# A change to a kernel

A Trainium2 kernel in raw Bass. Each change is traced through the code before it is run; then its result is given, and at the end why.

## The inputs

From the reference program:

~~~python
D_MODEL = 1024
BATCH = 1
SEQ = 1024
DEPTH = 1
N_MIXERS = 2
MLA_HEADS = 16
Q_LORA = 384
KV_LORA = 256
QK_NOPE = 64
QK_ROPE = 32
V_HEAD = 64
ROPE_THETA = 10000.0
Q_BLOCK = 128
MLA_IN = Q_LORA + KV_LORA + QK_ROPE
POOL_WINDOWS = (2, 4, 8, 16)
POOL_GROUPS = len(POOL_WINDOWS)
POOL_GROUP_DIM = D_MODEL // POOL_GROUPS
MOE_GROUPS = 4
EXPERTS_PER_GROUP = 8
N_EXPERTS = MOE_GROUPS * EXPERTS_PER_GROUP
MOE_TOP_K = 2
EXPERT_FF = D_MODEL // 4
DN_ALPHA = (2.0 * DEPTH) ** 0.25
DN_BETA = (8.0 * DEPTH) ** -0.25
LN_EPS = 1e-5
RMS_EPS = 1e-6
N_MLA_LAYERS = (DEPTH + N_MIXERS - 1) // N_MIXERS
N_POOL_LAYERS = DEPTH // N_MIXERS
kernel_name = 'hybrid_mla_pool_hmoe_deepnorm_adaln'
_drawn_inputs = setup_inputs
def setup_inputs(seed: int = 0) -> dict:
    key = jax.random.key(seed)
    ks = jax.random.split(key, 24)
    f32 = jnp.float32
    def nrm(k, shape, scale):
        return jax.random.normal(k, shape, f32) * scale
    offsets = jax.random.randint(ks[2], (BATCH, 1), 0, 1024, dtype=jnp.int32)
    positions = (offsets + jnp.arange(SEQ, dtype=jnp.int32)[None, :]).astype(jnp.int32)
    return {
        'x': nrm(ks[0], (BATCH, SEQ, D_MODEL), 1.0),
        'c': nrm(ks[1], (BATCH, D_MODEL), 1.0),
        'positions': positions,
        'w_mod': nrm(ks[3], (DEPTH, D_MODEL, 6 * D_MODEL), 0.5 * D_MODEL ** -0.5),
        'b_mod': nrm(ks[4], (DEPTH, 6 * D_MODEL), 0.01),
        'ln_g': 1.0 + nrm(ks[5], (DEPTH, 2, D_MODEL), 0.02),
        'ln_b': nrm(ks[6], (DEPTH, 2, D_MODEL), 0.01),
        'w_in': nrm(ks[7], (N_MLA_LAYERS, D_MODEL, MLA_IN), D_MODEL ** -0.5),
        'q_norm_g': 1.0 + nrm(ks[8], (N_MLA_LAYERS, Q_LORA), 0.02),
        'kv_norm_g': 1.0 + nrm(ks[9], (N_MLA_LAYERS, KV_LORA), 0.02),
        'w_uq': nrm(ks[10], (N_MLA_LAYERS, Q_LORA, MLA_HEADS * (QK_NOPE + QK_ROPE)), Q_LORA ** -0.5),
        'w_ukv': nrm(ks[11], (N_MLA_LAYERS, KV_LORA, MLA_HEADS * (QK_NOPE + V_HEAD)), KV_LORA ** -0.5),
        'w_o': nrm(ks[12], (N_MLA_LAYERS, MLA_HEADS * V_HEAD, D_MODEL), DN_BETA * (MLA_HEADS * V_HEAD) ** -0.5),
        'w_pool': nrm(ks[13], (N_POOL_LAYERS, POOL_GROUPS, POOL_GROUP_DIM, POOL_GROUP_DIM), DN_BETA * POOL_GROUP_DIM ** -0.5),
        'pool_scale': 1.0 + nrm(ks[14], (N_POOL_LAYERS, D_MODEL), 0.1),
        'w_group_router': nrm(ks[15], (DEPTH, D_MODEL, MOE_GROUPS), D_MODEL ** -0.5),
        'b_group_router': nrm(ks[16], (DEPTH, MOE_GROUPS), 0.01),
        'w_expert_router': nrm(ks[17], (DEPTH, D_MODEL, N_EXPERTS), D_MODEL ** -0.5),
        'b_expert_router': nrm(ks[18], (DEPTH, N_EXPERTS), 0.01),
        'w_gate': nrm(ks[19], (DEPTH, N_EXPERTS, D_MODEL, EXPERT_FF), D_MODEL ** -0.5),
        'w_up': nrm(ks[20], (DEPTH, N_EXPERTS, D_MODEL, EXPERT_FF), D_MODEL ** -0.5),
        'w_down': nrm(ks[21], (DEPTH, N_EXPERTS, EXPERT_FF, D_MODEL), DN_BETA * EXPERT_FF ** -0.5),
    }
def setup_inputs(seed=0):
    import zlib
    import numpy as np
    out = dict(_drawn_inputs(seed))
    spreads = {}
    factors = {'b_mod': 4.036,
     'ln_b': 3.02,
     'q_norm_g': 8.0,
     'kv_norm_g': 6.839,
     'b_group_router': 7.327,
     'b_expert_router': 5.462}
    for name, (base, spread) in spreads.items():
        noise = np.random.default_rng([zlib.crc32(name.encode()), seed]).standard_normal(out[name].shape)
        drawn = base * np.exp(spread * noise) if base else spread * noise
        out[name] = __import__('jax').numpy.asarray(drawn.astype(out[name].dtype))
    for name, factor in factors.items():
        out[name] = (out[name] * factor).astype(out[name].dtype)
    return out
~~~

## The kernel

This version passes the check below. Parts that the changes do not touch are left out, as marked.

~~~python
from contextlib import ExitStack
import numpy as np
import concourse.bass as bass
from concourse import mybir
F32, BF16, I32, U32 = mybir.dt.float32, mybir.dt.bfloat16, mybir.dt.int32, mybir.dt.uint32
ALU = mybir.AluOpType
ACT = mybir.ActivationFunctionType
AX = mybir.AxisListType
P = 128
D = 1024
S = 1024
T = S // P
KD = D // P
H = 16
QL, KVL, NOPE, ROPE, VH = 384, 256, 64, 32, 64
HR = ROPE // 2
ZW = QL + KVL + ROPE
QH = NOPE + ROPE
KVH = NOPE + VH
G, EPG = 4, 8
E = G * EPG
FF = 256
TOPK = 2
TILES_MAX = E + TOPK * S // P
LOOP_TABLE = TILES_MAX + 4
SCALE = float(QH) ** -0.5
# ... lines 27 to 35 left out
def build_trunk(nc, x, c, positions, w_mod, b_mod, ln_g, ln_b, w_in, q_norm_g, kv_norm_g, w_uq, w_ukv, w_o,
# ... lines 37 to 39 left out
    y_rows = nc.dram_tensor("y_rows", [TOPK * S, D], F32, kind="Internal").ap()
    ctx = ExitStack()
    with ctx:
        def sb(name, shape, dt=F32):
            return ctx.enter_context(nc.sbuf_tensor(name, shape, dt))
        def sem(name):
            return ctx.enter_context(nc.semaphore(name))
        PS = ctx.enter_context(nc.psum_tensor("banks", [P, 8, 512], F32))
        reg_x = sb("reg_x", [P, T * D])
        reg_h = sb("reg_h", [P, T * D])
        reg_mod = sb("reg_mod", [P, 6 * D])
        reg_up = sb("reg_up", [P, 3 * H * QH + 2 * H * KVH])
        reg_lat = sb("reg_lat", [P, 5 * D])
        reg_work = sb("reg_work", [P, 11264])
        x_tok = reg_x[:].rearrange("p (t d) -> p t d", t=T)
        wo_sb = reg_x[:].rearrange("p (k d) -> p k d", k=KD)
        hT = reg_h[:].rearrange("p (k s) -> p k s", k=KD)
        o_tok = reg_h[:].rearrange("p (t d) -> p t d", t=T)
        xa = o_tok
        acc = reg_mod[:]
        wuq_sb = reg_up[:, 0:3 * H * QH].rearrange("p (k n) -> p k n", k=3)
        wukv_sb = reg_up[:, 3 * H * QH:].rearrange("p (k n) -> p k n", k=2)
        qlatT = reg_lat[:, 0:3 * D].rearrange("p (k s) -> p k s", k=3)
        kvlatT = reg_lat[:, 3 * D:5 * D].rearrange("p (k s) -> p k s", k=2)
# ... lines 64 to 78 left out
        kT = [work(S) for _ in range(2)]
        qT = [work(S) for _ in range(2)]
        v_h = [work(T * VH).rearrange("p (t d) -> p t d", t=T) for _ in range(2)]
        k_h = work(T * NOPE).rearrange("p (t d) -> p t d", t=T)
        q_h = work(T * QH).rearrange("p (t d) -> p t d", t=T)
# ... lines 84 to 94 left out
        xg = [work(D) for _ in range(2)]
# ... lines 96 to 101 left out
        lng2, lnb2 = reg_lat[:, 0:D], reg_lat[:, D:2 * D]
        te_cmp = reg_lat[0:1, 2 * D:2 * D + LOOP_TABLE * E].rearrange("p (j e) -> p j e", e=E)
# ... lines 104 to 118 stand in the diff
        causal_bf = sb("causal_bf", [P, P], BF16)
        before_bf = sb("before_bf", [P, P], BF16)
        ones_bf = sb("ones_bf", [P, P], BF16)
        iota_row = sb("iota_row", [P, P])
        iota_tiles = sb("iota_tiles", [P, T])
        row_id = sb("row_id", [P, TOPK * T])
# ... lines 125 to 127 left out
        mod_cols = sb("mod_cols", [P, 2 * KD])
# ... lines 129 to 144 left out
        bn = sb("bn", [P, 2, 6])
# ... lines 146 to 148 left out
        shift = sb("shift", [P, T])
# ... lines 150 to 168 left out
        wts = sb("wts", [P, TOPK, T])
# ... lines 170 to 174 left out
        slot = sb("slot", [P, TOPK, T])
        row_f = sb("row_f", [P, LOOP_TABLE])
        pad = sb("pad", [P, LOOP_TABLE])
        slot_w = sb("slot_w", [P, LOOP_TABLE])
# ... lines 179 to 186 stand in the diff
        idx_now = [sb(f"idx_now{i}", [P, 1], U32) for i in range(2)]
        dst_now = [sb(f"dst_now{i}", [P, 1], U32) for i in range(2)]
# ... lines 189 to 195 stand in the diff
        ld_bmod = sem("ld_bmod")
        acc_zero = sem("acc_zero")
        ld_mod = [sem(f"ld_mod{i}") for i in range(MOD_BUFS)]
# ... lines 199 to 204 left out
        xT_out = sem("xT_out")
        cols_done = sem("cols_done")
        cols_out = sem("cols_out")
# ... lines 208 to 214 left out
        znT_out = sem("znT_out")
# ... lines 216 to 221 left out
        proj_out = sem("proj_out")
# ... lines 223 to 231 left out
        bc_done = sem("bc_done")
        bc_out = sem("bc_out")
        ld_ln = sem("ld_ln")
        ld_ln2 = sem("ld_ln2")
# ... lines 236 to 242 left out
        xa_done = sem("xa_done")
# ... lines 244 to 250 left out
        rt_exp = sem("rt_exp")
# ... lines 252 to 257 stand in the diff
        table_done = sem("table_done")
# ... lines 259 to 261 left out
        gathered = [sem(f"gathered{i}") for i in range(2)]
# ... lines 263 to 265 left out
        hid_done = sem("hid_done")
# ... lines 267 to 270 left out
        ye_done = sem("ye_done")
# ... lines 272 to 281 stand in the diff
        y_free = sem("y_free")
        shift_done = sem("shift_done")
        norm_done = sem("norm_done")
        scaled = sem("scaled")
        vec = sem("vec")
        pol = sem("pol")
# ... lines 288 to 293 stand in the diff
                sp.dma_start(c_col[:], c.rearrange("o (k p) -> p (o k)", p=P)).then_inc(ld_small, 16)
# ... lines 295 to 299 left out
            sp.dma_start(b_rt[:, 0:G], b_gr.broadcast_to([P, G])).then_inc(ld_small, 16)
            sp.dma_start(b_rt[:, G:], b_er.broadcast_to([P, E])).then_inc(ld_small, 16)
            x_t = x[0].rearrange("(t p) d -> p t d", p=P)
            wm = w_mod[0].rearrange("(k p) n -> p k n", p=P)
            def load_mod(n):
                if n >= MOD_BUFS:
                    sp.wait_ge(mod_done, n - MOD_BUFS + 1)
                sec, k = n // KD, n % KD
                sp.dma_start(mod_w[n % MOD_BUFS], wm[:, k, sec * 2 * D:(sec + 1) * 2 * D]).then_inc(ld_mod[n % MOD_BUFS], 16)
            for n in range(MOD_BUFS):
                load_mod(n)
            sp.wait_ge(acc_zero, 1)
            sp.dma_start(acc[0:1, :], b_mod).then_inc(ld_bmod, 16)
            for half in range(2):
                sp.dma_start(x_tok[:, half * 4:half * 4 + 4, :], x_t[:, half * 4:half * 4 + 4, :]).then_inc(ld_x, 16)
            for n in range(MOD_BUFS, KD):
                load_mod(n)
            sp.dma_start(win_sb, w_in[0].rearrange("(k p) n -> p k n", p=P)).then_inc(ld_win, 16)
            for n in range(KD, MOD_STEPS):
# ... lines 319 to 325 left out
            sp.dma_start(Ga, ln_g[0, 0:1, :].broadcast_to([P, D])).then_inc(ld_ln, 16)
            sp.dma_start(Ba, ln_b[0, 0:1, :].broadcast_to([P, D])).then_inc(ld_ln, 16)
            for t in range(T):
                if t >= 2:
                    sp.wait_ge(std_in, t - 1)
                sp.dma_start(xs[t % 2], x_t[:, t, :]).then_inc(ld_xs[t % 2], 16)
                if t >= 1:
                    sp.wait_ge(h2_done, t)
                    sp.dma_start(h2_rows[(t - 1) * P:t * P, :], h2[(t - 1) % 2]).then_inc(h2_stored[(t - 1) % 2], 16)
# ... lines 335 to 344 stand in the diff
                    sp.dma_start(wgu[b][:, :, at0:at0 + FF],
                                 w[0, bass.ds(e, 1)].rearrange("o (p k) n -> p (o k) n", p=P)).then_inc(ld_gu[b], 16)
# ... lines 347 to 403 stand in the diff
                    pe.wait_ge(z_out, t - 1)
                for lo, hi in ((0, 512), (512, ZW)):
                    for k in range(KD):
# ... lines 407 to 409 left out
            def zn_tile(t):
                pe.wait_ge(zn_done, t + 1)
                if t >= 1:
                    pe.wait_ge(znT_out, t)
                for j in range(5):
                    bank, off = (4, j) if j < 3 else (5, j - 3)
# ... lines 416 to 421 stand in the diff
                zn_tile(t)
            pe.wait_ge(krot_done, 1)
            for half in range(2):
                for t in range(4):
                    ins = nc.tensor.transpose(PS[0:ROPE, 6 + half, t * P:(t + 1) * P], k_rot[:, half * 4 + t, :], ident[:])
            ins.then_inc(krT_done, 1)
# ... lines 428 to 454 stand in the diff
                if not (isinstance(h, int) and h == 0 and i < 2):
                    pe.wait_ge(exp_done, h * T + (i - 1))
                if i == 0:
                    pe.wait_ge(proj_out, h * PROJ + PROJ)
# ... lines 459 to 507 left out
            values(H - 1, 1, T - 2)
# ... lines 509 to 521 stand in the diff
                    pe.wait_ge(oT_out, 2 * t)
# ... lines 523 to 536 left out
            def route(t):
                pe.wait_ge(h2_done, t + 1)
                for half in range(2):
                    if t >= 1 or half == 1:
                        pe.wait_ge(h2T_out, 2 * t + half)
                    else:
                        pe.wait_ge(bc_out, 8)
# ... lines 544 to 554 left out
            for t in range(T):
# ... lines 556 to 562 stand in the diff
            for t in range(T):
                for u in range(t + 1):
                    mm(PS[:, 0, t * E:(t + 1) * E], before_bf[:] if u == t else ones_bf[:], member[:, u, :], u == 0, u == t)
            for u in range(T):
# ... lines 567 to 574 stand in the diff
                pe.wait_ge(gathered[b], i * 16 + 16)
                if not (isinstance(i, int) and i == 0 and b == 0):
# ... lines 577 to 583 left out
            def hidden(i, b):
# ... lines 585 to 589 left out
                ins.then_inc(hid_done, 1)
# ... lines 591 to 595 left out
            def down(i, b):
# ... lines 597 to 602 left out
                ins.then_inc(ye_done, 1)
# ... lines 604 to 618 left out
        def _(act):
            act.wait_ge(ld_small, 16 * 8)
# ... lines 621 to 629 stand in the diff
            nc.scalar.activation(cos_t[:], turns[:], ACT.Sin).then_inc(trig_done, 1)
            for t in range(T):
                act.wait_ge(z_out, t + 1)
                nc.scalar.activation(sq_junk, zs[t % 2][:, 0:QL], ACT.Square, scale=QL ** -0.5, accum_out=ms[:, t, 0:1]).then_inc(ms_done, 1)
# ... lines 634 to 637 left out
                nc.scalar.activation(rms[:, t, :], ms[:, t, :], ACT.Sqrt, bias=eps_rms[:]).then_inc(rms_done, 1)
                act.wait_ge(znT_done, t + 1)
                for j in range(5):
                    src = PS[:, 4, j * P:(j + 1) * P] if j < 3 else PS[:, 5, (j - 3) * P:(j - 2) * P]
                    dst = qlatT[:, j, t * P:(t + 1) * P] if j < 3 else kvlatT[:, j - 3, t * P:(t + 1) * P]
                    gw = qg_col[:, j:j + 1] if j < 3 else kvg_col[:, j - 3:j - 2]
                    ins = nc.scalar.activation(dst, src, ACT.Copy, scale=gw)
                ins.then_inc(znT_out, 1)
            act.wait_ge(krT_done, 1)
            for q in range(2):
                for half in range(2):
                    ins = nc.scalar.activation(kT[q][NOPE:QH, half * 512:(half + 1) * 512], PS[0:ROPE, 6 + half, :], ACT.Copy)
# ... lines 650 to 667 stand in the diff
                if not (isinstance(h, int) and h == 0 and i < 2):
                    act.wait_ge(pT_done, h * 12 + (group_at(i - 2) + (1 if 0 <= i - 2 < 4 else 2)))
                b, w = 2 * (i % 2), (i + 1) * P
                nc.scalar.activation(probs[i % 2][:, 0:w], PS[:, b:b + 2, :].rearrange("p a n -> p (a n)")[:, 0:w], ACT.Exp,
                                     bias=neg_max[:, i:i + 1], accum_out=row_sum[:, hp * T + i:hp * T + i + 1]).then_inc(exp_done, 1)
# ... lines 673 to 687 left out
            for t in range(T):
                def oT_copy(t):
                    if t >= 2:
                        act.wait_ge(yo_done, t - 1)
                    for half in range(2):
                        act.wait_ge(oT_done, 2 * t + half + 1)
                        nc.scalar.activation(oT[t % 2][:, half * 4:half * 4 + 4, :],
                                             PS[:, half, :].rearrange("p (k q) -> p k q", k=4), ACT.Copy).then_inc(oT_out, 1)
# ... lines 696 to 700 left out
                nc.scalar.activation(std[:, t:t + 1], mv[:, t, 1:2], ACT.Sqrt, bias=eps_ln[:]).then_inc(std_done, 1)
                for half in range(2):
# ... lines 703 to 705 left out
                    nc.scalar.activation(h2T[:, half * 4:half * 4 + 4, :],
                                         PS[:, 6, :].rearrange("p (k q) -> p k q", k=4), ACT.Copy).then_inc(h2T_out, 1)
# ... lines 708 to 711 left out
            rounds = act.value_load(rounds_i[0:1, 0:1], min_val=T - 1, max_val=TILES_MAX // 2 - 1)
            def rows_out(i, b):
                act.wait_ge(xgT_done, i * 2 + (b + 1))
                nc.scalar.activation(xgT[b][:, 0:4, :], PS[:, 0, :].rearrange("p (k q) -> p k q", k=4), ACT.Copy).then_inc(xgT_outA, 1)
            def silu(i, b):
                act.wait_ge(hid_done, i * 2 + (b + 1))
# ... lines 718 to 725 left out
            silu(rounds, 1)
            for t in range(T):
# ... lines 728 to 734 stand in the diff
            links = [0]
            def then(ins):
                links[0] += 1
                ins.then_inc(vec, 1)
                dve.wait_ge(vec, links[0])
            dve_ = nc.vector
            dve_.memset(acc, 0.0).then_inc(acc_zero, 1)
# ... lines 742 to 746 left out
            def mod_step(n):
                sec, k = n // KD, n % KD
# ... lines 749 to 752 left out
                dve_.scalar_tensor_tensor(out=a, in0=mod_w[n % MOD_BUFS], scalar=c_act[:, k:k + 1], in1=a,
                                          op0=ALU.mult, op1=ALU.add).then_inc(mod_done, 1)
# ... lines 755 to 762 stand in the diff
            then(dve_.tensor_copy(pos_f[:], pos_i[:]))
            then(dve_.tensor_tensor(ang[:], pos_f[:].unsqueeze(2).broadcast_to([P, T, HR]),
                                    freq[:].unsqueeze(1).broadcast_to([P, T, HR]), ALU.mult))
# ... lines 766 to 803 left out
            def finish(h, hp, i):
                dve.wait_ge(exp_done, h * T + (i + 1))
                dve_.reciprocal(inv_sum[:, i:i + 1], row_sum[:, hp * T + i:hp * T + i + 1]).then_inc(inv_done, 1)
# ... lines 807 to 830 left out
            for m in range(8):
                half = slice((m % 2) * 512, (m % 2) * 512 + 512)
                src = PS[:, 6 + m % 2, :]
                dve.wait_ge(bc_done, m + 1)
# ... lines 835 to 839 left out
                elif m < 6:
                    dve.wait_ge(bc_out, m - 1)
# ... lines 842 to 844 left out
                ins.then_inc(bc_out, 1)
            dve.wait_ge(bc_out, 8)
            then(dve_.tensor_scalar(Ga, Ga, ALPHA, None, ALU.mult))
            then(dve_.tensor_scalar(Ba, Ba, ALPHA, None, ALU.mult))
            def normalise(t, r):
                dve_.bn_stats(bn[:, 0, :], r[:, 0:512])
                then(dve_.bn_stats(bn[:, 1, :], r[:, 512:D]))
                dve_.bn_aggr(mv[:, t, :], bn[:].rearrange("p a b -> p (a b)")).then_inc(std_in, 1)
# ... lines 853 to 855 left out
            def choose(t):
                dve.wait_ge(lg_done, t + 1)
                dve_.tensor_tensor(logits[:, t, :], PS[:, 7, 0:G + E], b_rt[:], ALU.add).then_inc(lg_out, 1)
# ... lines 859 to 870 left out
            for t in range(T):
# ... lines 872 to 876 left out
                if t >= 2:
                    dve.wait_ge(xa_done, t - 1)
# ... lines 879 to 885 left out
                then(dve_.tensor_tensor(h2[t % 2], r, A2, ALU.mult))
# ... lines 887 to 892 stand in the diff
            dve_.tensor_tensor(g_exp[:], logits[:, :, 0:G], g_top[:, :, 0:1].broadcast_to([P, T, G]), ALU.subtract)
            dve_.tensor_tensor(e_dif[:], e_top[:, :, 1], e_top[:, :, 0], ALU.subtract).then_inc(rt_exp_in, 1)
            for a in range(TOPK):
# ... lines 896 to 900 left out
            dve_.tensor_tensor(member[:], hot[:, 0], hot[:, 1], ALU.add).then_inc(member_done, 1)
# ... lines 902 to 914 left out
            then(dve_.tensor_tensor(te_cmp, iota_row[0:1, 0:LOOP_TABLE].unsqueeze(2).broadcast_to([1, LOOP_TABLE, E]),
                                    tile_end[0:1, :].unsqueeze(1).broadcast_to([1, LOOP_TABLE, E]), ALU.is_ge))
            then(dve_.tensor_reduce(te_f[:], te_cmp, AX.X, ALU.add))
            then(dve_.tensor_scalar(te_f[:], te_f[:], float(E - 1), None, ALU.min))
# ... lines 919 to 925 stand in the diff
            for a in range(TOPK):
                then(dve_.tensor_tensor(picked[:, a], hot[:, a], place, ALU.mult))
            then(dve_.tensor_reduce(slot[:], picked, AX.X, ALU.add))
# ... lines 929 to 948 stand in the diff
            then(dve_.scalar_tensor_tensor(out=row_f[:], in0=idx_f[:], scalar=-1.0, in1=pad[:], op0=ALU.add, op1=ALU.add))
# ... lines 950 to 954 left out
            rounds = dve.value_load(rounds_i[0:1, 0:1], min_val=T - 1, max_val=TILES_MAX // 2 - 1)
# ... lines 956 to 964 left out
            def result_out(i, b):
                dve.wait_ge(ye_done, i * 2 + (b + 1))
                dve.wait_ge(y_free, i * 2 + (b + 1))
                dve_.scalar_tensor_tensor(out=y_e[b], in0=PS[:, 6:8, :].rearrange("p a n -> p (a n)"),
                                          scalar=slot_w[:, bass.ds(i * 2 + b, 1)], in1=g2p, op0=ALU.mult, op1=ALU.mult).then_inc(ye_out, 1)
            dve.sem_inc(ye_out, 1)
# ... lines 971 to 980 left out
            gated(rounds, 1)
            result_out(rounds, 0)
# ... lines 983 to 1009 stand in the diff
            def then(ins):
                links[0] += 1
                ins.then_inc(pol, 1)
                pool.wait_ge(pol, links[0])
            g_ = nc.gpsimd
# ... lines 1015 to 1032 left out
            pool.sem_inc(consts, 1)
# ... lines 1034 to 1041 left out
            g_.tensor_tensor(k_rot[:, :, HR:ROPE], rope_k[:, 2], rope_k[:, 3], ALU.add).then_inc(krot_done, 1)
            def rotate(h):
                pool.wait_ge(proj_out, h * PROJ + 2)
# ... lines 1045 to 1048 left out
                g_.tensor_tensor(rope_tmp[:, 3], q2, cos_t[:], ALU.mult).then_inc(rot_half, 1)
                pool.wait_ge(rot_half, h + 1)
                g_.tensor_tensor(q1, rope_tmp[:, 0], rope_tmp[:, 1], ALU.subtract)
                g_.tensor_tensor(q2, rope_tmp[:, 2], rope_tmp[:, 3], ALU.add).then_inc(q_rot, 1)
            with pool.Fori(0, H) as h:
                rotate(h)
            for t in range(T):
# ... lines 1056 to 1058 left out
                g_.tensor_tensor(xa[:, t, :], xa[:, t, :], Ba, ALU.add).then_inc(xa_done, 1)
            pool.wait_ge(xa_done, T)
            pool.wait_ge(h2_stored[0], 16 * (T // 2))
            pool.wait_ge(h2_stored[1], 16 * (T // 2))
# ... lines 1063 to 1074 stand in the diff
                g_.tensor_copy(dst_now[b][:], dst_u[:, bass.ds(n, 1)]).then_inc(idx_set, 1)
                pool.wait_ge(idx_set, n + 2)
                if ahead:
                    pool.sem_inc(idx_seen, 1)
                    gather(1 - b)
                pool.wait_ge(ye_out, n + 2)
# ... lines 1081 to 1088 stand in the diff
            pool.wait_ge(idx_set, 1)
            gather(0)
            gather(1)
# ... lines 1092 to 1109 stand in the diff
        "w_group_router", "b_group_router", "w_expert_router", "b_expert_router", "w_gate", "w_up", "w_down"]
# ... lines 1111 to 1123 left out
~~~

## The check

Each version is built for the chip and then run in the instruction-level simulator with its race detector on. The run must end, and the outputs must be finite and agree with the reference within bounds. A version can fail by a data race, a semaphore race, a deadlock, NaN or inf, wrong values, a read of memory that it has not written, or a refusal by the build. The simulator fills memory that was never written with NaN and refuses most reads of bytes that still belong to an earlier tile.

## Change 1, to the kernel above

~~~diff
--- before.py
+++ after.py
@@ -104,15 +104,15 @@
         place = reg_lat[:, 4 * D:4 * D + T * E].rearrange("p (t e) -> p t e", e=E)
         picked = reg_lat[:, 4 * D + T * E:4 * D + 3 * T * E].rearrange("p (a t e) -> p a t e", a=TOPK, e=E)
         hot = reg_x[:, 7 * D:7 * D + TOPK * T * E].rearrange("p (a t e) -> p a t e", a=TOPK, t=T)
+        hot_in = reg_x[:, 0:TOPK * T * P].rearrange("p (a t j) -> p a t j", a=TOPK, t=T)
+        hot_dv = reg_x[:, 2 * D:2 * D + TOPK * T * 2 * TILES_MAX].rearrange("p (n a j) -> p n a j", n=TOPK * T, a=2)
         over = reg_x[:, 7 * D + TOPK * T * E:7 * D + 3 * T * E].rearrange("p (e t) -> p e t", t=T)
         wgu = [reg_mod[:, 0:KD * 2 * FF].rearrange("p (k n) -> p k n", k=KD),
                reg_up[:, 0:KD * 2 * FF].rearrange("p (k n) -> p k n", k=KD)]
         wdn = [reg_mod[:, KD * 2 * FF:KD * 2 * FF + 2 * D].rearrange("p (k n) -> p k n", k=2),
                reg_up[:, KD * 2 * FF:KD * 2 * FF + 2 * D].rearrange("p (k n) -> p k n", k=2)]
-        ya = [reg_x[:, i * D:(i + 1) * D] for i in range(2)]
-        yb = [reg_x[:, (2 + i) * D:(3 + i) * D] for i in range(2)]
-        yo = [reg_x[:, (4 + i) * D:(5 + i) * D] for i in range(2)]
-        r2 = [reg_x[:, (6 + i) * D:(7 + i) * D] for i in range(2)]
+        y_at = [reg_x[:, i * D:(i + 1) * D] for i in range(8)] + [reg_up[:, i * D:(i + 1) * D] for i in range(8)]
+        ya, yb = y_at[0::2], y_at[1::2]
         ident = sb("ident", [P, P])
         ones = sb("ones", [P, P])
         ident_bf = sb("ident_bf", [P, P], BF16)
@@ -179,8 +179,6 @@
         past = sb("past", [P, LOOP_TABLE])
         slot_in = sb("slot_in", [P, TOPK, T])
         slot_dv = sb("slot_dv", [P, TOPK, T])
-        hot_in = [sb(f"hot_in{i}", [P, P]) for i in range(2)]
-        hot_dv = [sb(f"hot_dv{i}", [P, 2, TILES_MAX]) for i in range(2)]
         idx_f = sb("idx_f", [P, LOOP_TABLE])
         idx_u = sb("idx_u", [P, LOOP_TABLE], U32)
         dst_u = sb("dst_u", [P, LOOP_TABLE], U32)
@@ -189,7 +187,7 @@
         te_f = sb("te_f", [1, LOOP_TABLE])
         te_i = sb("te_i", [1, LOOP_TABLE], I32)
         rounds_f = sb("rounds_f", [1, 2])
-        rounds_i = sb("rounds_i", [1, 1], I32)
+        rounds_i = sb("rounds_i", [1, 2], I32)
         consts = sem("consts")
         ld_x = sem("ld_x")
         ld_small = sem("ld_small")
@@ -252,6 +250,7 @@
         member_done = sem("member_done")
         rank_done = sem("rank_done")
         rank_out = sem("rank_out")
+        place_known = sem("place_known")
         hot_done = sem("hot_done")
         idx_acc = sem("idx_acc")
         tiles_known = sem("tiles_known")
@@ -272,10 +271,10 @@
         ye_out = sem("ye_out")
         y_stored = [sem(f"y_stored{i}") for i in range(2)]
         y_all = sem("y_all")
-        ld_y = [sem(f"ld_y{i}") for i in range(2)]
-        comb_done = sem("comb_done")
+        ld_y = [sem(f"ld_y{i}") for i in range(T)]
+        added = sem("added")
         out_done = sem("out_done")
-        stored = [sem(f"stored{i}") for i in range(2)]
+        stored = sem("stored")
         rot_half = sem("rot_half")
         k_turn = sem("k_turn")
         idx_seen = sem("idx_seen")
@@ -288,6 +287,7 @@
         block = ctx.enter_context(nc.Block())
         MOD_STEPS = 3 * KD
         PROJ = 8
+        POOL_ADDS = 2
         @block.sync
         def _(sp):
             with nc.allow_non_contiguous_dma(reason="four vectors of at most 1024 elements"):
@@ -335,10 +335,7 @@
             sp.wait_ge(h2_done, T)
             sp.dma_start(h2_rows[(T - 1) * P:, :], h2[(T - 1) % 2]).then_inc(h2_stored[(T - 1) % 2], 16)
             sp.wait_ge(tiles_known, 1)
-            sp.wait_ge(xa_done, T)
-            sp.dma_start(lng2, ln_g[0, 1:2, :].broadcast_to([P, D])).then_inc(ld_ln2, 16)
-            sp.dma_start(lnb2, ln_b[0, 1:2, :].broadcast_to([P, D])).then_inc(ld_ln2, 16)
-            rounds = sp.value_load(rounds_i[0:1, 0:1], min_val=T - 1, max_val=TILES_MAX // 2 - 1)
+            rounds_less = sp.value_load(rounds_i[0:1, 1:2], min_val=T - 2, max_val=TILES_MAX // 2 - 2)
             def load_weights(j, b):
                 e = sp.value_load(te_i[0:1, bass.ds(j, 1)], min_val=0, max_val=E - 1)
                 for w, at0 in ((w_gate, 0), (w_up, FF)):
@@ -347,57 +344,55 @@
                 return e
             def load_down(e, b):
                 sp.dma_start(wdn[b], w_down[0, bass.ds(e, 1)].rearrange("o (p k) n -> p (o k) n", p=P)).then_inc(ld_dn[b], 16)
+            def refill(i, b, both):
+                if both:
+                    sp.wait_ge(hid_done, i * 2 + (b + 2))
+                    load_weights(i * 2 + (b + 3), 1 - b)
+                sp.wait_ge(ye_done, i * 2 + (b + 1))
+                load_down(sp.value_load(te_i[0:1, bass.ds(i * 2 + (b + 2), 1)], min_val=0, max_val=E - 1), b)
             for b in range(2):
                 load_down(load_weights(b, b), b)
-            with sp.Fori(0, rounds) as i:
+            sp.dma_start(lng2, ln_g[0, 1:2, :].broadcast_to([P, D])).then_inc(ld_ln2, 16)
+            sp.dma_start(lnb2, ln_b[0, 1:2, :].broadcast_to([P, D])).then_inc(ld_ln2, 16)
+            sp.wait_ge(hid_done, 1)
+            load_weights(2, 0)
+            with sp.Fori(0, rounds_less) as i:
                 for b in range(2):
-                    nxt = i * 2 + (b + 2)
-                    sp.wait_ge(hid_done, i * 2 + (b + 1))
-                    e = load_weights(nxt, b)
-                    sp.wait_ge(ye_done, i * 2 + (b + 1))
-                    load_down(e, b)
+                    refill(i, b, True)
+            refill(rounds_less, 0, True)
+            refill(rounds_less, 1, False)
             sp.wait_ge(y_all, 1)
-            def load_pair(t):
-                if t >= 2:
-                    sp.wait_ge(comb_done, t - 1)
+            for t in range(T):
                 for a, dst in ((0, ya), (1, yb)):
-                    sp.dma_start(dst[t % 2], y_rows[a * S + t * P:a * S + (t + 1) * P, :]).then_inc(ld_y[t % 2], 16)
-            load_pair(0)
-            load_pair(1)
+                    sp.dma_start(dst[t], y_rows[a * S + t * P:a * S + (t + 1) * P, :]).then_inc(ld_y[t], 16)
             for t in range(T):
-                if t >= 2:
-                    load_pair(t)
-                if t >= 1:
-                    sp.wait_ge(out_done, t)
-                    sp.dma_start(out[0, (t - 1) * P:t * P, :], yo[(t - 1) % 2]).then_inc(stored[(t - 1) % 2], 16)
-            sp.wait_ge(out_done, T)
-            sp.dma_start(out[0, (T - 1) * P:, :], yo[(T - 1) % 2]).then_inc(stored[(T - 1) % 2], 16)
-            for b in range(2):
-                sp.wait_ge(stored[b], 16 * (T // 2))
+                sp.wait_ge(out_done, t + 1)
+                sp.dma_start(out[0, t * P:(t + 1) * P, :], yb[t]).then_inc(stored, 16)
+            sp.wait_ge(stored, 16 * T)
         @block.tensor
         def _(pe):
             def mm(o, a, b, start, stop):
                 return nc.tensor.matmul(o, a, b, start=start, stop=stop, skip_group_check=True)
             pe.wait_ge(consts, 1)
             def xT_group(g):
-                k, half = g // 2, g % 2
-                pe.wait_ge(ld_x, 16 * 2)
+                half, k = g // KD, g % KD
+                pe.wait_ge(ld_x, 16 * (half + 1))
                 if g >= 4:
                     pe.wait_ge(xT_out, g - 3)
                 for t in range(4):
-                    ins = nc.tensor.transpose(PS[:, g % 4, t * P:(t + 1) * P],
+                    ins = nc.tensor.transpose(PS[:, 4 + g % 4, t * P:(t + 1) * P],
                                               x_tok[:, half * 4 + t, k * P:(k + 1) * P], ident[:])
                 ins.then_inc(xT_done, 1)
             for g in range(4):
                 xT_group(g)
             pe.wait_ge(mod_done, KD)
             for j in range(2 * KD):
-                ins = mm(PS[:, 7, j:j + 1], acc[:, j * P:(j + 1) * P], ones[:, 0:1], True, True)
+                ins = mm(PS[:, 0, j:j + 1], acc[:, j * P:(j + 1) * P], ones[:, 0:1], True, True)
             ins.then_inc(cols_done, 1)
-            for g in range(4, 16):
+            for g in range(4, KD):
                 xT_group(g)
             pe.wait_ge(ld_win, 16)
-            pe.wait_ge(xT_out, 16)
+            pe.wait_ge(xT_out, KD)
             def z_tile(t):
                 b = 2 * (t % 2)
                 if t >= 2:
@@ -416,6 +411,9 @@
                     ins = nc.tensor.transpose(PS[:, bank, off * P:(off + 1) * P], zs[t % 2][:, j * P:(j + 1) * P], ident[:])
                 ins.then_inc(znT_done, 1)
             z_tile(0)
+            for g in range(KD, 2 * KD):
+                xT_group(g)
+            pe.wait_ge(xT_out, 2 * KD)
             for t in range(T):
                 if t + 1 < T:
                     z_tile(t + 1)
@@ -428,27 +426,36 @@
             pe.wait_ge(ld_up, 32)
             pe.wait_ge(znT_out, T)
             def project(m, hn, hp):
-                pe.wait_ge(proj_out, hn * PROJ + m)
+                bank = proj_bank(hn, m)
+                if isinstance(hn, int) and hn == 0:
+                    if m >= 4 or m == 0:
+                        pe.wait_ge(znT_out, T)
+                    if m >= 4:
+                        pe.wait_ge(proj_out, m - 3)
+                    if m == 6:
+                        pe.wait_ge(proj_out, 2)
+                else:
+                    pe.wait_ge(proj_out, hn * PROJ + m)
                 half = m % 2
                 if m < 2:
                     for t in range(4):
                         for k in range(3):
-                            ins = mm(PS[:, 6, t * QH:(t + 1) * QH], qlatT[:, k, (half * 4 + t) * P:(half * 4 + t + 1) * P],
+                            ins = mm(PS[:, bank, t * QH:(t + 1) * QH], qlatT[:, k, (half * 4 + t) * P:(half * 4 + t + 1) * P],
                                      wuq_sb[:, k, bass.ds(hn * QH, QH)], k == 0, k == 2)
                 elif m < 4:
                     for t in range(4):
                         for k in range(2):
-                            ins = mm(PS[:, 6, t * KVH:(t + 1) * KVH], kvlatT[:, k, (half * 4 + t) * P:(half * 4 + t + 1) * P],
+                            ins = mm(PS[:, bank, t * KVH:(t + 1) * KVH], kvlatT[:, k, (half * 4 + t) * P:(half * 4 + t + 1) * P],
                                      wukv_sb[:, k, bass.ds(hn * KVH, KVH)], k == 0, k == 1)
                 elif m < 6:
                     pe.sem_inc(k_turn, 1)
                     for t in range(4):
-                        ins = nc.tensor.transpose(PS[0:NOPE, 6, t * P:(t + 1) * P], k_h[:, half * 4 + t, :], ident[:])
+                        ins = nc.tensor.transpose(PS[0:NOPE, bank, t * P:(t + 1) * P], k_h[:, half * 4 + t, :], ident[:])
                 else:
                     if m == 6:
                         pe.wait_ge(q_rot, hn + 1)
                     for t in range(4):
-                        ins = nc.tensor.transpose(PS[0:QH, 6, t * P:(t + 1) * P], q_h[:, half * 4 + t, :], ident[:])
+                        ins = nc.tensor.transpose(PS[0:QH, bank, t * P:(t + 1) * P], q_h[:, half * 4 + t, :], ident[:])
                 ins.then_inc(proj_done, 1)
             def scores(h, hp, i):
                 b, w = 2 * (i % 2), (i + 1) * P
@@ -509,13 +516,14 @@
             values(H - 1, 1, T - 1)
             pe.wait_ge(o_out, H * T)
             pe.wait_ge(mod_done, MOD_STEPS)
-            for n, sec in enumerate((2, 4, 3, 5)):
-                for half in range(2):
-                    m = 2 * n + half
-                    if m >= 2:
-                        pe.wait_ge(bc_out, m - 1)
-                    mm(PS[:, 6 + m % 2, :], ones[:], acc[:, sec * D + half * 512:sec * D + half * 512 + 512],
-                       True, True).then_inc(bc_done, 1)
+            def mod_row(m):
+                sec, half = (2, 4, 3, 5)[m // 2], m % 2
+                if m >= 2:
+                    pe.wait_ge(bc_out, m - 1)
+                mm(PS[:, 6 + m % 2, :], ones[:], acc[:, sec * D + half * 512:sec * D + half * 512 + 512],
+                   True, True).then_inc(bc_done, 1)
+            mod_row(0)
+            mod_row(1)
             pe.wait_ge(ld_wo, 16)
             def turn_o(t):
                 if t >= 1:
@@ -556,7 +564,10 @@
                 if t + 1 < T:
                     turn_o(t + 1)
                 out_proj(t)
-                if t >= 1:
+                if t == 0:
+                    for m in range(2, 8):
+                        mod_row(m)
+                else:
                     route(t - 1)
             route(T - 1)
             pe.wait_ge(member_done, 1)
@@ -567,8 +578,11 @@
                 ins = mm(PS[:, 1, 0:E], ones_bf[:], member[:, u, :], u == 0, u == T - 1)
             ins.then_inc(rank_done, 1)
             for n in range(TOPK * T):
-                pe.wait_ge(hot_done, n + 1)
-                mm(PS[:, 2, 0:2 * TILES_MAX], hot_in[n % 2][:], hot_dv[n % 2][:].rearrange("p a j -> p (a j)"), n == 0, n == TOPK * T - 1).then_inc(idx_acc, 1)
+                if n % 4 == 0:
+                    pe.wait_ge(hot_done, n // 4 + 1)
+                ins = mm(PS[:, 2, 0:2 * TILES_MAX], hot_in[:, n // T, n % T, :], hot_dv[:, n].rearrange("p a j -> p (a j)"),
+                         n == 0, n == TOPK * T - 1)
+            ins.then_inc(idx_acc, 1)
             pe.wait_ge(table_done, 1)
             rounds = pe.value_load(rounds_i[0:1, 0:1], min_val=T - 1, max_val=TILES_MAX // 2 - 1)
             def turn_rows(i, b):
@@ -621,9 +635,9 @@
             nc.scalar.activation(c_act[:], c_col[:], ACT.Silu).then_inc(c_ready, 1)
             act.wait_ge(cols_out, 1)
             for g in range(16):
-                k, half = g // 2, g % 2
+                half, k = g // KD, g % KD
                 act.wait_ge(xT_done, g + 1)
-                nc.scalar.activation(hT[:, k, half * 512:(half + 1) * 512], PS[:, g % 4, :], ACT.Identity,
+                nc.scalar.activation(hT[:, k, half * 512:(half + 1) * 512], PS[:, 4 + g % 4, :], ACT.Identity,
                                      bias=mod_cols[:, k:k + 1], scale=mod_cols[:, KD + k:KD + k + 1]).then_inc(xT_out, 1)
             act.wait_ge(ang_done, 1)
             nc.scalar.activation(sin_t[:], ang[:], ACT.Sin)
@@ -650,18 +664,18 @@
             ins.then_inc(krT_out, 1)
             def copy_out(m, hn, hp):
                 act.wait_ge(proj_done, hn * PROJ + (m + 1))
-                half = m % 2
+                half, bank = m % 2, proj_bank(hn, m)
                 ts = slice(half * 4, half * 4 + 4)
                 if m < 2:
-                    ins = nc.scalar.activation(q_h[:, ts, :], PS[:, 6, 0:4 * QH].rearrange("p (t d) -> p t d", t=4), ACT.Copy)
+                    ins = nc.scalar.activation(q_h[:, ts, :], PS[:, bank, 0:4 * QH].rearrange("p (t d) -> p t d", t=4), ACT.Copy)
                 elif m < 4:
-                    src = PS[:, 6, :].rearrange("p (t d) -> p t d", t=4)
+                    src = PS[:, bank, :].rearrange("p (t d) -> p t d", t=4)
                     nc.scalar.activation(k_h[:, ts, :], src[:, :, 0:NOPE], ACT.Copy)
                     ins = nc.scalar.activation(v_h[hp][:, ts, :], src[:, :, NOPE:], ACT.Copy)
                 elif m < 6:
-                    ins = nc.scalar.activation(kT[hp][0:NOPE, half * 512:(half + 1) * 512], PS[0:NOPE, 6, :], ACT.Copy)
+                    ins = nc.scalar.activation(kT[hp][0:NOPE, half * 512:(half + 1) * 512], PS[0:NOPE, bank, :], ACT.Copy)
                 else:
-                    ins = nc.scalar.activation(qT[hp][0:QH, half * 512:(half + 1) * 512], PS[0:QH, 6, :], ACT.Copy, scale=SCALE)
+                    ins = nc.scalar.activation(qT[hp][0:QH, half * 512:(half + 1) * 512], PS[0:QH, bank, :], ACT.Copy, scale=SCALE)
                 ins.then_inc(proj_out, 1)
             def softmax(h, hp, i):
                 act.wait_ge(max_done, h * T + (i + 1))
@@ -728,7 +742,7 @@
                 act.wait_ge(std_in, T + t + 1)
                 nc.scalar.activation(std[:, T + t:T + t + 1], mv[:, T + t, 1:2], ACT.Sqrt, bias=eps_ln[:]).then_inc(std_done, 1)
                 act.wait_ge(shift_done, t + 1)
-                nc.scalar.activation(r2[t % 2], r2[t % 2], ACT.Identity, bias=shift[:, t:t + 1],
+                nc.scalar.activation(ya[t], ya[t], ACT.Identity, bias=shift[:, t:t + 1],
                                      scale=rstd[:, T + t:T + t + 1]).then_inc(norm_done, 1)
         @block.vector
         def _(dve):
@@ -755,8 +769,8 @@
             for n in range(KD):
                 mod_step(n)
             dve.wait_ge(cols_done, 1)
-            dve_.tensor_copy(mod_cols[:, 0:KD], PS[:, 7, 0:KD])
-            dve_.tensor_scalar(mod_cols[:, KD:], PS[:, 7, KD:2 * KD], 1.0, None, ALU.add).then_inc(cols_out, 1)
+            dve_.tensor_copy(mod_cols[:, 0:KD], PS[:, 0, 0:KD])
+            dve_.tensor_scalar(mod_cols[:, KD:], PS[:, 0, KD:2 * KD], 1.0, None, ALU.add).then_inc(cols_out, 1)
             for n in range(KD, KD + 6):
                 mod_step(n)
             dve.wait_ge(consts, 1)
@@ -887,6 +901,9 @@
                 dve_.tensor_tensor(h2[t % 2], h2[t % 2], B2, ALU.add).then_inc(h2_done, 1)
                 if t >= 1:
                     choose(t - 1)
+            for b in range(2):
+                ins = dve_.memset(xg[b], 0.0)
+            then(ins)
             choose(T - 1)
             dve.wait_ge(xa_done, T)
             then(dve_.memset(idx_f[:], 0.0))
@@ -919,7 +936,8 @@
             then(dve_.tensor_copy(te_i[:], te_f[:]))
             then(dve_.tensor_scalar(rounds_f[:, 0:1], tile_end[0:1, E - 1:E], 0.5, 0.25, ALU.mult, ALU.add))
             then(dve_.tensor_scalar(rounds_f[:, 0:1], rounds_f[:, 0:1], ROUND, -ROUND - 1.0, ALU.add, ALU.add))
-            dve_.tensor_copy(rounds_i[:], rounds_f[:, 0:1]).then_inc(tiles_known, 1)
+            then(dve_.tensor_scalar(rounds_f[:, 1:2], rounds_f[:, 0:1], -1.0, None, ALU.add))
+            dve_.tensor_copy(rounds_i[:], rounds_f[:]).then_inc(tiles_known, 1)
             then(dve_.tensor_tensor(base[:], tile_end[:], n_tiles[:], ALU.subtract))
             then(dve_.scalar_tensor_tensor(out=place, in0=base[:].unsqueeze(1).broadcast_to([P, T, E]), scalar=float(P),
                                            in1=PS[:, 0, 0:T * E].rearrange("p (t e) -> p t e", t=T), op0=ALU.mult, op1=ALU.add))
@@ -929,20 +947,21 @@
             then(dve_.tensor_scalar(slot_dv[:], slot[:], 1.0 / P, -0.5 + 0.5 / P, ALU.mult, ALU.add))
             then(dve_.tensor_scalar(slot_dv[:], slot_dv[:], ROUND, None, ALU.add))
             then(dve_.tensor_scalar(slot_dv[:], slot_dv[:], -ROUND, None, ALU.add))
-            then(dve_.scalar_tensor_tensor(out=slot_in[:], in0=slot_dv[:], scalar=-float(P), in1=slot[:], op0=ALU.mult, op1=ALU.add))
-            for n in range(TOPK * T):
-                a, t = n // T, n % T
-                if n >= 2:
-                    dve.wait_ge(idx_acc, n - 1)
-                dve_.tensor_scalar(hot_in[n % 2][:], iota_row[:], slot_in[:, a, t:t + 1], None, ALU.is_equal)
-                dve_.tensor_scalar(hot_dv[n % 2][:, 1, :], iota_row[:, 0:TILES_MAX], slot_dv[:, a, t:t + 1], wts[:, a, t:t + 1],
-                                   ALU.is_equal, ALU.mult)
-                dve_.tensor_scalar(hot_dv[n % 2][:, 0, :], iota_row[:, 0:TILES_MAX], slot_dv[:, a, t:t + 1], row_id[:, a * T + t:a * T + t + 1],
-                                   ALU.is_equal, ALU.mult).then_inc(hot_done, 1)
-            for b in range(2):
-                ins = dve_.memset(xg[b], 0.0)
-            then(ins)
-            dve.wait_ge(idx_acc, TOPK * T)
+            dve_.scalar_tensor_tensor(out=slot_in[:], in0=slot_dv[:], scalar=-float(P), in1=slot[:], op0=ALU.mult,
+                                      op1=ALU.add).then_inc(place_known, 1)
+            then(dve_.tensor_tensor(hot_dv[:, :, 1, :], iota_row[:, 0:TILES_MAX].unsqueeze(1).broadcast_to([P, TOPK * T, TILES_MAX]),
+                                    slot_dv[:].rearrange("p a t -> p (a t)").unsqueeze(2).broadcast_to([P, TOPK * T, TILES_MAX]),
+                                    ALU.is_equal))
+            then(dve_.tensor_tensor(hot_dv[:, :, 0, :], hot_dv[:, :, 1, :],
+                                    row_id[:].unsqueeze(2).broadcast_to([P, TOPK * T, TILES_MAX]), ALU.mult))
+            dve_.tensor_tensor(hot_dv[:, :, 1, :], hot_dv[:, :, 1, :],
+                               wts[:].rearrange("p a t -> p (a t)").unsqueeze(2).broadcast_to([P, TOPK * T, TILES_MAX]), ALU.mult)
+            dve.wait_ge(place_known, 1)
+            for n in range(0, TOPK * T, 4):
+                a, ts = n // T, slice(n % T, n % T + 4)
+                dve_.tensor_tensor(hot_in[:, a, ts, :], iota_row[:].unsqueeze(1).broadcast_to([P, 4, P]),
+                                   slot_in[:, a, ts].unsqueeze(2).broadcast_to([P, 4, P]), ALU.is_equal).then_inc(hot_done, 1)
+            dve.wait_ge(idx_acc, 1)
             dve_.tensor_copy(slot_w[:, 0:TILES_MAX], PS[:, 2, TILES_MAX:2 * TILES_MAX])
             then(dve_.tensor_copy(idx_f[:, 0:TILES_MAX], PS[:, 2, 0:TILES_MAX]))
             then(dve_.tensor_scalar(pad[:], idx_f[:], 0.0, 4.0 * S, ALU.is_equal, ALU.mult))
@@ -983,27 +1002,31 @@
             hidden_out(rounds, 1)
             result_out(rounds, 1)
             dve.wait_ge(ld_ln2, 32)
-            def last_part(t):
-                dve.wait_ge(norm_done, t + 1)
-                dve_.tensor_tensor(r2[t % 2], r2[t % 2], lng2, ALU.mult).then_inc(scaled, 1)
-            for t in range(T):
-                b = t % 2
-                dve.wait_ge(ld_y[b], 32 * (t // 2 + 1))
-                then(dve_.tensor_tensor(ya[b], ya[b], yb[b], ALU.add))
-                if t >= 2:
-                    dve.wait_ge(out_done, t - 1)
-                dve_.tensor_tensor(r2[b], ya[b], xa[:, t, :], ALU.add).then_inc(comb_done, 1)
-                dve.wait_ge(comb_done, t + 1)
-                dve_.bn_stats(bn[:, 0, :], r2[b][:, 0:512])
-                then(dve_.bn_stats(bn[:, 1, :], r2[b][:, 512:D]))
+            def residual(t):
+                dve.wait_ge(ld_y[t], 32)
+                if t % POOL_ADDS == POOL_ADDS - 1:
+                    dve.wait_ge(added, t // POOL_ADDS + 1)
+                else:
+                    then(dve_.tensor_tensor(ya[t], ya[t], yb[t], ALU.add))
+                then(dve_.tensor_tensor(ya[t], ya[t], xa[:, t, :], ALU.add))
+                dve_.bn_stats(bn[:, 0, :], ya[t][:, 0:512])
+                then(dve_.bn_stats(bn[:, 1, :], ya[t][:, 512:D]))
                 dve_.bn_aggr(mv[:, T + t, :], bn[:].rearrange("p a b -> p (a b)")).then_inc(std_in, 1)
+            def shifts(t):
                 dve.wait_ge(std_done, T + t + 1)
                 then(dve_.reciprocal(rstd[:, T + t:T + t + 1], std[:, T + t:T + t + 1]))
                 dve_.scalar_tensor_tensor(out=shift[:, t:t + 1], in0=mv[:, T + t, 0:1], scalar=-1.0, in1=rstd[:, T + t:T + t + 1],
                                           op0=ALU.mult, op1=ALU.mult).then_inc(shift_done, 1)
-                if t >= 1:
-                    last_part(t - 1)
-            last_part(T - 1)
+            def weigh(t):
+                dve.wait_ge(norm_done, t + 1)
+                dve_.tensor_tensor(ya[t], ya[t], lng2, ALU.mult).then_inc(scaled, 1)
+            for t in range(T + 2):
+                if t < T:
+                    residual(t)
+                if 1 <= t <= T:
+                    shifts(t - 1)
+                if t >= 2:
+                    weigh(t - 2)
         @block.gpsimd
         def _(pool):
             links = [0]
@@ -1063,12 +1086,13 @@
             pool.wait_ge(h2T_done, 2 * T)
             pool.wait_ge(table_done, 1)
             rounds = pool.value_load(rounds_i[0:1, 0:1], min_val=T - 1, max_val=TILES_MAX // 2 - 1)
-            last = pool.snap(rounds * 16 + 32)
+            rows_all = pool.snap(rounds * 16 + 32)
+            y_both = pool.snap(rounds * 16 + 16)
             def gather(b):
                 g_.indirect_dma_start(xg[b], None, h2_rows, bass.IndirectOffsetOnAxis(idx_now[b][:, 0:1], 0),
                                       bounds_check=S - 1, oob_is_err=False).then_inc(gathered[b], 16)
-            def scatter(i, b, ahead):
-                n = i * 2 + b
+            def scatter(i, c, ahead):
+                n, b = i * 2 + c, c % 2
                 if ahead:
                     pool.wait_ge(xgT_done, n + 2)
                     g_.tensor_copy(idx_now[1 - b][:], idx_u[:, bass.ds(n + 3, 1)])
@@ -1081,8 +1105,9 @@
                 pool.sem_inc(idx_seen, 1)
                 g_.indirect_dma_start(y_rows, bass.IndirectOffsetOnAxis(dst_now[b][:, 0:1], 0), y_e[b], None,
                                       bounds_check=TOPK * S - 1, oob_is_err=False).then_inc(y_stored[b], 16)
-                pool.wait_ge(y_stored[b], i * 16 + 16)
-                pool.sem_inc(y_free, 1)
+                if c >= 1:
+                    pool.wait_ge(y_stored[1 - b], i * 16 + 16)
+                    pool.sem_inc(y_free, 1)
             pool.sem_inc(y_free, 2)
             g_.tensor_copy(idx_now[0][:], idx_u[:, 0:1])
             g_.tensor_copy(idx_now[1][:], idx_u[:, 1:2]).then_inc(idx_set, 1)
@@ -1092,18 +1117,28 @@
             pool.wait_ge(xgT_done, 1)
             then(g_.tensor_copy(idx_now[0][:], idx_u[:, 2:3]))
             gather(0)
+            scatter(0, 0, True)
             with pool.Fori(0, rounds) as i:
-                for b in range(2):
-                    scatter(i, b, True)
-            scatter(rounds, 0, False)
+                for c in (1, 2):
+                    scatter(i, c, True)
             scatter(rounds, 1, False)
-            pool.wait_ge(gathered[0], last)
+            pool.wait_ge(y_stored[1], y_both)
+            pool.wait_ge(gathered[0], rows_all)
+            pool.wait_ge(gathered[1], rows_all)
             pool.sem_inc(y_all, 1)
-            for t in range(T):
+            def add_bias(t):
                 pool.wait_ge(scaled, t + 1)
-                if t >= 2:
-                    pool.wait_ge(stored[t % 2], 16 * (t // 2))
-                g_.tensor_tensor(yo[t % 2], r2[t % 2], lnb2, ALU.add).then_inc(out_done, 1)
+                g_.tensor_tensor(yb[t], ya[t], lnb2, ALU.add).then_inc(out_done, 1)
+            pool.wait_ge(ld_ln2, 32)
+            for t in range(POOL_ADDS - 1, T, POOL_ADDS):
+                pool.wait_ge(ld_y[t], 32)
+                g_.tensor_tensor(ya[t], ya[t], yb[t], ALU.add).then_inc(added, 1)
+                for u in range(max(0, t - 3), t - 1):
+                    add_bias(u)
+            for u in range(T - 2, T):
+                add_bias(u)
+def proj_bank(h, m):
+    return (6, 7, 4, 5)[m % 4] if isinstance(h, int) and h == 0 else 6
 def group_at(i):
     return sum(1 if j < 4 else 2 for j in range(i)) if i >= 0 else -sum(1 if j % T < 4 else 2 for j in range(i, 0))
 _INS = ["x", "c", "positions", "w_mod", "b_mod", "ln_g", "ln_b", "w_in", "q_norm_g", "kv_norm_g", "w_uq", "w_ukv", "w_o",
~~~

### Trace

1. The hunks in order.
- Views: `hot_in` = reg_x 0:2048, `hot_dv` = reg_x 2048:3584 (16·2·48). `y_at` is eight 1024-wide pieces of reg_x and eight of reg_up.
- Old `hot_in`/`hot_dv` tensors go; `rounds_i` becomes [1,2].
- Semaphores: `place_known`, eight `ld_y`, `added`, one `stored`; `comb_done` goes.
- SP: `rounds_less`, `refill`, later lng2/lnb2 loads, all y loads issued at once, output from `yb[t]`.
- PE: `xT_group` goes half-major in banks 4-7, waits `16 * (half + 1)`; mod columns move to bank 0; the second half comes after `z_tile(0)`.
- PE: `project` uses `proj_bank` and new waits for head 0; `mod_row` is split; the hot matmuls wait per four.
- Act: banks follow; the last normalise runs on `ya[t]`.
- DVE: bank 0 columns, `xg` memset earlier, one-hots in bulk, new tail.
- Pool: scatter lags by one, `add_bias`, alternate adds.

2. Views. reg_up holds 3·16·96 + 2·16·128 = 8704 columns and `y_at` needs 8192, so it fits. reg_up also holds `wgu[1]` and `wdn[1]`. The y loads follow `sp.wait_ge(y_all, 1)`, and `y_all` follows every scatter, each of which follows `ye_out`, hence the last `down`. `hot` at 7D is beyond 3584, so the one-hots do not touch it.

3. SP weights, with r = `rounds`. Tiles 0 and 1 load first, then `wait_ge(hid_done, 1)` and tile 2 into buffer 0. Trip i=0, b=0: `hid_done` >= 2, tile 3 into buffer 1, `ye_done` >= 1, down weights of tile 2. b=1: `hid_done` >= 3, tile 4 into buffer 0, `ye_done` >= 2, down of tile 3. At i=3, b=0 it is 8, tile 9, `ye_done` 7, down of tile 8. After the loop, i=r-1: `hid_done` >= 2r, tile 2r+1, then down of 2r and 2r+1. Every tile is loaded once, and each overwrite follows its last reader. The PE loop order is in left-out lines; no shown wait needs a load placed behind it.

4. `rounds_less`: `rounds_f[:, 1:2]` is written before `tensor_copy(rounds_i[:], rounds_f[:])`, and SP reads after `tiles_known`. The minimum 6 = T-2 agrees. The dropped `xa_done` wait on SP is carried by DVE, which does `dve.wait_ge(xa_done, T)` before its `tiles_known` increment.

5. `xT_group`. Does `pe.wait_ge(ld_x, 16 * (half + 1))` prove that half 0 of x has landed? SP issues `for half in range(2): sp.dma_start(x_tok[:, half * 4:half * 4 + 4, :], ...).then_inc(ld_x, 16)` with no wait between the two. Both are in flight together and both increment `ld_x`. Groups 0-7 have half=0 and wait for 16, though 32 increments are coming. The Trainium skill (DMA: Bandwidth & Descriptors) says that each engine's completion adds one, that completion is not in order per issuing engine, and that with two DMAs in flight on one semaphore the early completions of the second fill the count of the first. So 16 can be reached with, say, 10 from half 0 and 6 from half 1, and the transposes may read rows of `x_tok` still being written. The old wait was `16 * 2`, the total, which only both DMAs can give. Nothing else orders group 0 behind the first load: before it PE only waits `consts`. This is a wait that different increments can meet.

6. Banks there. Mod columns write bank 0, and DVE reads bank 0 before `cols_out`. Act waits `cols_out` before its first hT write, so `pe.wait_ge(xT_out, KD)` puts `z_tile(0)` (banks 0, 1) behind that read. Groups 8-15 use banks 4-7 with `xT_out` >= g-3, and write hT columns 512 and up while `z_tile(0)` reads columns 0-127. `zn_tile` in banks 4 and 5 follows `xT_out` 16. No conflict.

7. `project` for head 0. Banks for m=0..7 are 6,7,4,5,6,7,4,5. Bank reuse: m=4 waits `proj_out` >= 1, so the bank 6 copy of m=0 is out; m=7 waits 4. That covers banks. Is the data covered too? m=4 transposes `k_h[:, half * 4 + t, :]` for half 0, which `copy_out` writes at m=2, counted as `proj_out` = 3. The wait is only `m - 3` = 1. m=5 reads half 1, written at m=3 (count 4), and waits 2. The old wait was `hn * PROJ + m`, thus 4. `pe.sem_inc(k_turn, 1)` is an increment, not a wait. In the printed lines nothing orders the m=2 copy before the m=4 read, a second fault: a data race on `k_h`. The m=6 read of `q_h` is closed by `q_rot`. The call sites are left out, so a wait there cannot be excluded. The wait for the k_rot copy out of banks 6 and 7 is not shown either.

8. One-hots. `hot_dv[:, :, 1, :]` is written, then product row 0 behind `then`, then row 1 scaled in place, which follows the read of row 1 through the same `then`. `hot_in` blocks of four increment `hot_done`, 4 in all. PE waits `n // 4 + 1`, at n=12 for 4. The unsignalled row 1 write precedes the four increments in DVE's strict FIFO; the first `hot_in` write waits `place_known`. Completion of the row 1 write before `hot_done` is less plainly stated, but DVE instructions drain in order. `idx_acc` is 1, matching the wait.

9. Scatter. The prologue `scatter(0, 0, True)` issues on `y_stored[0]`. i=0, c=1: n=1, issues on `y_stored[1]`, waits `y_stored[0]` >= 16. c=2: n=2, issues on `y_stored[0]`, waits `y_stored[1]` >= 16. One DMA per semaphore is in flight. The last c=1 at r waits `y_stored[0]` >= 16r+16, and then `y_both` = 16r+16 closes the other. `y_free` begins at 2 and gains one per later step, enough for DVE's n+1 wait.

10. Tail. DVE residual waits `ld_y[t]` 32, alone on its semaphore. For odd t Pool adds and increments `added`, 1 to 4. Pool at t=3 needs `scaled` for u=0,1, at t=5 for u=2,3; DVE weighs u=1 after residual(3), which needs `added` 2, made before the `add_bias` calls of that trip. No cycle. `stored` is awaited only at its total, 128.

11. Weighing. Two faults stand: the partial `ld_x` wait of step 5, and the `k_h` read of step 7. The `ld_x` wait is met first, at the first PE transposes, and holds on every build since both DMAs are unordered increments of one semaphore. The `k_h` race comes later and is the second choice. The forecast is a semaphore race on `ld_x`.

Verdict before the run: it fails with a semaphore race (chance of passing: 6 in 100).

### Result

The version failed with a semaphore race.

~~~text
SemaphoreRace: PE (I-398) waits for semaphore $101 ld_x >= 16, which can be met by SP (I-66) (incremented it to 16) and also by SP (I-67) (incremented it to 32): on hardware the wait may pass after either.
~~~

## Trying a fix

Step 5 found it: PE I-398 is a group's wait for 16 on $101 `ld_x`; SP I-66 and I-67 are the two unordered half loads. Separate semaphores distinguish them without stalling SP. Step 7's early `k_h` read is mended too: m=4 and 5 need counts 3 and 4.

~~~diff
--- before.py
+++ after.py
@@ -190,5 +190,5 @@
         rounds_i = sb("rounds_i", [1, 2], I32)
         consts = sem("consts")
-        ld_x = sem("ld_x")
+        ld_x = [sem(f"ld_x{i}") for i in range(2)]
         ld_small = sem("ld_small")
         ld_bmod = sem("ld_bmod")
@@ -312,5 +312,5 @@
             sp.dma_start(acc[0:1, :], b_mod).then_inc(ld_bmod, 16)
             for half in range(2):
-                sp.dma_start(x_tok[:, half * 4:half * 4 + 4, :], x_t[:, half * 4:half * 4 + 4, :]).then_inc(ld_x, 16)
+                sp.dma_start(x_tok[:, half * 4:half * 4 + 4, :], x_t[:, half * 4:half * 4 + 4, :]).then_inc(ld_x[half], 16)
             for n in range(MOD_BUFS, KD):
                 load_mod(n)
@@ -377,5 +377,5 @@
             def xT_group(g):
                 half, k = g // KD, g % KD
-                pe.wait_ge(ld_x, 16 * (half + 1))
+                pe.wait_ge(ld_x[half], 16)
                 if g >= 4:
                     pe.wait_ge(xT_out, g - 3)
@@ -432,5 +432,5 @@
                         pe.wait_ge(znT_out, T)
                     if m >= 4:
-                        pe.wait_ge(proj_out, m - 3)
+                        pe.wait_ge(proj_out, m - 1 if m < 6 else m - 3)
                     if m == 6:
                         pe.wait_ge(proj_out, 2)
~~~

Each half's 16 now comes from one DMA, so each group proves its own rows landed. Head 0's m=4 and m=5 wait for copies PE has already fed, so no cycle arises. One semaphore is added. A left-out use of `ld_x` would break the build, and the early `xg` memset may overlap a work view still in use; neither can be checked from the printed lines, so a pass is only likelier than not. Chance of passing: 69 in 100.

The patched version passed the check.

The run confirms that the patch cures the fault: each half load has its own semaphore, awaited at its full 16; the patched version was not run on a chip. The half-by-half start stays. Head 0's m=4 and m=5 give up running ahead of the `k_h` copies. No run tested that hunk alone, so neither the `k_h` fault nor the need for it is proven, and the call sites are left out. The forecast's doubts about left-out lines were guesses that the pass did not bear out. No other printed place needs mending.

## Why change 1 failed

The rule that decides the case stands in the message and in the Trainium skill (DMA: Bandwidth & Descriptors): the engines of a DMA finish independently, so of two DMAs in flight on one semaphore the later one's early completions can fill the count of the earlier. Before the change `pe.wait_ge(ld_x, 16 * 2)` protected these lines by the total. A chip would be harmed too: the transposes may read stale rows of `x_tok`; that harm is not run here.

The trace in hindsight. The forecast was right, and step 5 decided it.

Step 7 has one slip: after the m=5 sentence it says "thus 4". `hn * PROJ + m` gives 4 for m=4 but 5 for m=5. Its second fault, the `k_h` read, is not in the message. The patched version waits for the counts 3 and 4 that step 7 named, so it no longer has that fault; as a failure by itself it was not run. Step 10 calls the wait for 32 on `ld_y[t]` alone on its semaphore; that holds for the tile only, since two loads, into `ya[t]` and `yb[t]`, increment it, and the wait is safe because 32 is their total.

Steps 3 and 7 lean on left-out lines: the PE loop order, the call sites, and the k_rot copy out of banks 6 and 7. The patched version keeps those lines as they are, and its run raised no objection there. Whether a left-out wait already covered the `k_h` read stays open, since the patch tightened that wait before any run reached it.

To carry over. When a change lowers a wait on a DMA semaphore from the total to a part of it, check each DMA whose increments it no longer counts: they must be ordered after the wait, or after the increments that it does count. If they are ordered after neither, as with two loads in flight together, the part does not prove that the load it stands for has landed.
